# HGRN2 phase: ordering of the per-level score accumulation on the Vector engine, within the five-engine head pipeline

A Trainium2 kernel in raw Bass, reviewed for correctness before it was run.

## The reference

~~~python
import math
import jax, jax.numpy as jnp
from jax import lax
import numpy as np
D_MODEL = 1024
BATCH = 1
SEQ = 512
DEPTH = 2
CHUNK = 64
Q_BLOCK = 128
N_MIXERS = 2
FOX_HEADS = 16
FOX_HEAD_DIM = D_MODEL // FOX_HEADS
HGRN_EXPAND = 128
HGRN_HEADS = D_MODEL // HGRN_EXPAND
HGRN_HEAD_DIM = HGRN_EXPAND
D_FF = -(-8 * D_MODEL // (3 * 256)) * 256
N_FOX = (DEPTH + 1) // 2
N_HGRN = DEPTH // 2
EPS = 1e-6
def rmsnorm(x, g):
    x32 = x.astype(jnp.float32)
    y = x32 * lax.rsqrt(jnp.mean(x32 * x32, axis=-1, keepdims=True) + EPS)
    return (y * g.astype(jnp.float32)).astype(x.dtype)
def fox_attention(h, w_in, b_f, w_out):
    bsz, seq, _ = h.shape
    proj = jnp.einsum('bsd,de->bse', h, w_in)
    q, k, v, f_logit = jnp.split(proj, [D_MODEL, 2 * D_MODEL, 3 * D_MODEL], axis=-1)
    def heads(t):
        return t.reshape(bsz, seq, FOX_HEADS, FOX_HEAD_DIM).transpose(0, 2, 1, 3)
    q = heads(q) * (FOX_HEAD_DIM ** -0.5)
    k = heads(k)
    v = heads(v)
    log_f = jax.nn.log_sigmoid(f_logit.astype(jnp.float32) + b_f.astype(jnp.float32))
    c = jnp.cumsum(log_f, axis=1).transpose(0, 2, 1)
    key_pos = jnp.arange(seq)
    def q_block(blk):
        start = blk * Q_BLOCK
        qb = lax.dynamic_slice_in_dim(q, start, Q_BLOCK, axis=2)
        cb = lax.dynamic_slice_in_dim(c, start, Q_BLOCK, axis=2)
        q_pos = start + jnp.arange(Q_BLOCK)
        logits = jnp.einsum('bhqd,bhkd->bhqk', qb, k).astype(jnp.float32)
        logits = logits + cb[:, :, :, None] - c[:, :, None, :]
        logits = jnp.where(q_pos[:, None] >= key_pos[None, :], logits, -jnp.inf)
        p = jax.nn.softmax(logits, axis=-1).astype(v.dtype)
        return jnp.einsum('bhqk,bhkd->bhqd', p, v)
    out = lax.map(q_block, jnp.arange(seq // Q_BLOCK))
    out = out.transpose(1, 0, 3, 2, 4).reshape(bsz, seq, D_MODEL)
    return jnp.einsum('bsd,de->bse', out, w_out)
def hgrn2_recurrence(h, w_in, lb, g_norm_w, w_out):
    bsz, seq, _ = h.shape
    n_chunks = seq // CHUNK
    proj = jnp.einsum('bsd,de->bse', h, w_in)
    q, f_logit, i_val, g = jnp.split(proj, [D_MODEL, 2 * D_MODEL, 3 * D_MODEL], axis=-1)
    f = lb + (1.0 - lb) * jax.nn.sigmoid(f_logit.astype(jnp.float32))
    log_f = jnp.log(f)
    k = 1.0 - f
    def to_chunks(t):
        t = t.astype(jnp.float32).reshape(bsz, n_chunks, CHUNK, HGRN_HEADS, HGRN_HEAD_DIM)
        return t.transpose(1, 0, 3, 2, 4)
    qc = to_chunks(q)
    kc = to_chunks(k)
    vc = to_chunks(i_val)
    bc = jnp.cumsum(to_chunks(log_f), axis=3)
    causal = jnp.arange(CHUNK)[:, None] >= jnp.arange(CHUNK)[None, :]
    def step(state, xs):
        q_t, k_t, v_t, b_t = xs
        o_inter = jnp.einsum('bhtk,bhkv->bhtv', q_t * jnp.exp(b_t), state)
        diff = b_t[:, :, :, None, :] - b_t[:, :, None, :, :]
        decay = jnp.exp(jnp.where(causal[:, :, None], diff, -jnp.inf))
        scores = jnp.einsum('bhtk,bhsk,bhtsk->bhts', q_t, k_t, decay)
        o = o_inter + jnp.einsum('bhts,bhsv->bhtv', scores, v_t)
        b_last = b_t[:, :, -1, :]
        k_dec = k_t * jnp.exp(b_last[:, :, None, :] - b_t)
        new_state = jnp.exp(b_last)[..., None] * state + jnp.einsum('bhsk,bhsv->bhkv', k_dec, v_t)
        return new_state, o
    state0 = jnp.zeros((bsz, HGRN_HEADS, HGRN_HEAD_DIM, HGRN_HEAD_DIM), jnp.float32)
    _, o = lax.scan(step, state0, (qc, kc, vc, bc))
    o = o.transpose(1, 0, 3, 2, 4).reshape(bsz, seq, HGRN_HEADS, HGRN_HEAD_DIM)
    g = g.astype(jnp.float32).reshape(bsz, seq, HGRN_HEADS, HGRN_HEAD_DIM)
    o = rmsnorm(o, g_norm_w) * jax.nn.silu(g)
    return jnp.einsum('bsd,de->bse', o.reshape(bsz, seq, D_MODEL).astype(h.dtype), w_out)
def swiglu_ffn(h, w_in, w_out):
    gate, up = jnp.split(jnp.einsum('bsd,df->bsf', h, w_in), 2, axis=-1)
    return jnp.einsum('bsf,fd->bsd', jax.nn.silu(gate) * up, w_out)
def first_inputs(seed: int = 0) -> dict:
    key = jax.random.key(seed)
    ks = jax.random.split(key, 11)
    f32 = jnp.float32
    def normal(k, shape, fan_in):
        return jax.random.normal(k, shape, f32) * (fan_in ** -0.5)
    x = jax.random.normal(ks[0], (BATCH, SEQ, D_MODEL), f32)
    fox_w_in = normal(ks[1], (N_FOX, D_MODEL, 3 * D_MODEL + FOX_HEADS), D_MODEL)
    fox_b_f = jax.random.uniform(ks[2], (N_FOX, FOX_HEADS), f32, 1.0, 4.0)
    fox_w_out = normal(ks[3], (N_FOX, D_MODEL, D_MODEL), D_MODEL)
    hgrn_w_in = normal(ks[4], (N_HGRN, D_MODEL, 4 * D_MODEL), D_MODEL)
    hgrn_lb_table = 0.5 * jax.random.normal(ks[5], (DEPTH + 1, D_MODEL), f32)
    hgrn_gnorm = 1.0 + 0.02 * jax.random.normal(ks[6], (N_HGRN, HGRN_HEAD_DIM), f32)
    hgrn_w_out = normal(ks[7], (N_HGRN, D_MODEL, D_MODEL), D_MODEL)
    ffn_w_in = normal(ks[8], (DEPTH, D_MODEL, 2 * D_FF), D_MODEL)
    ffn_w_out = normal(ks[9], (DEPTH, D_FF, D_MODEL), D_FF)
    norm_gains = 1.0 + 0.02 * jax.random.normal(ks[10], (DEPTH, 4, D_MODEL), f32)
    return {'x': x, 'fox_w_in': fox_w_in, 'fox_b_f': fox_b_f, 'fox_w_out': fox_w_out,
            'hgrn_w_in': hgrn_w_in, 'hgrn_lb_table': hgrn_lb_table, 'hgrn_gnorm': hgrn_gnorm,
            'hgrn_w_out': hgrn_w_out, 'ffn_w_in': ffn_w_in, 'ffn_w_out': ffn_w_out,
            'norm_gains': norm_gains}
def first_block(x, fox_w_in, fox_b_f, fox_w_out, hgrn_w_in, hgrn_lb_table, hgrn_gnorm,
              hgrn_w_out, ffn_w_in, ffn_w_out, norm_gains):
    lower_bounds = jnp.cumsum(jax.nn.softmax(hgrn_lb_table.astype(jnp.float32), axis=0), axis=0)
    h = x
    for layer in range(DEPTH):
        j = layer // N_MIXERS
        hn = rmsnorm(h, norm_gains[layer, 0])
        if layer % N_MIXERS == 0:
            mixed = fox_attention(hn, fox_w_in[j], fox_b_f[j], fox_w_out[j])
        else:
            mixed = hgrn2_recurrence(hn, hgrn_w_in[j], lower_bounds[layer], hgrn_gnorm[j],
                                     hgrn_w_out[j])
        h = h + rmsnorm(mixed, norm_gains[layer, 1])
        hn = rmsnorm(h, norm_gains[layer, 2])
        h = h + rmsnorm(swiglu_ffn(hn, ffn_w_in[layer], ffn_w_out[layer]), norm_gains[layer, 3])
    return h
NORM_EPS = 1e-6
SB_HEADS = 8
SB_HEAD_DIM = 64
SB_WIDTH = SB_HEADS * SB_HEAD_DIM
POOL_WINDOWS = (2, 4, 8, 16)
POOL_GROUPS = len(POOL_WINDOWS)
POOL_WIDTH = D_MODEL - SB_WIDTH
POOL_GROUP_DIM = POOL_WIDTH // POOL_GROUPS
EVEN_IN_WIDTH = 3 * SB_WIDTH + POOL_WIDTH
EVEN_MIX_WIDTH = SB_WIDTH + POOL_WIDTH
GLA_HEADS = 4
GLA_KEY_WIDTH = D_MODEL // 2
GLA_VALUE_WIDTH = D_MODEL
GLA_KEY_DIM = GLA_KEY_WIDTH // GLA_HEADS
GLA_VALUE_DIM = GLA_VALUE_WIDTH // GLA_HEADS
GLA_GATE_RANK = 16
GLA_TAU = 16.0
ODD_IN_WIDTH = 2 * GLA_KEY_WIDTH + 2 * GLA_VALUE_WIDTH + GLA_GATE_RANK
FFN_HIDDEN = 2816
CONV_WIDTH = 3
N_EVEN = (DEPTH + 1) // 2
N_ODD = DEPTH // 2
def rms_norm(x, gain):
    xf = x.astype(jnp.float32)
    y = xf * lax.rsqrt(jnp.mean(xf * xf, axis=-1, keepdims=True) + NORM_EPS)
    return (y * gain.astype(jnp.float32)).astype(x.dtype)
def stick_breaking_attention(q, k, v):
    b, s, h, dh = q.shape
    qh = jnp.transpose(q, (0, 2, 1, 3))
    kh = jnp.transpose(k, (0, 2, 1, 3))
    vh = jnp.transpose(v, (0, 2, 1, 3))
    scale = dh ** -0.5
    key_pos = jnp.arange(s)
    def block(i):
        start = i * Q_BLOCK
        q_blk = lax.dynamic_slice_in_dim(qh, start, Q_BLOCK, axis=2)
        z = jnp.einsum('bhqd,bhkd->bhqk', q_blk, kh,
                       preferred_element_type=jnp.float32) * scale
        q_pos = start + jnp.arange(Q_BLOCK)
        visible = key_pos[None, :] < q_pos[:, None]
        log_fail = jnp.where(visible, jax.nn.log_sigmoid(-z), 0.0)
        cum_rev = lax.cumsum(log_fail, axis=3, reverse=True)
        later = jnp.concatenate([cum_rev[..., 1:], jnp.zeros_like(cum_rev[..., :1])], axis=-1)
        weights = jnp.where(visible, jnp.exp(jax.nn.log_sigmoid(z) + later), 0.0)
        return jnp.einsum('bhqk,bhkd->bhqd', weights.astype(vh.dtype), vh)
    out = lax.map(block, jnp.arange(s // Q_BLOCK))
    return jnp.transpose(out, (1, 0, 3, 2, 4)).reshape(b, s, h * dh)
def multiscale_pool(xb, pool_w, pool_scale):
    b, s, _ = xb.shape
    groups = xb.reshape(b, s, POOL_GROUPS, POOL_GROUP_DIM)
    prefix = jnp.cumsum(groups.astype(jnp.float32), axis=1)
    prefix = jnp.pad(prefix, ((0, 0), (1, 0), (0, 0), (0, 0)))
    pos = jnp.arange(1, s + 1, dtype=jnp.float32)
    outs = []
    for g, w in enumerate(POOL_WINDOWS):
        pg = jnp.pad(prefix[:, :, g], ((0, 0), (w - 1, 0), (0, 0)))
        window_sum = pg[:, w:] - pg[:, :s]
        count = jnp.minimum(pos, float(w))[None, :, None]
        pooled = window_sum / count - groups[:, :, g].astype(jnp.float32)
        outs.append(jnp.einsum('bsc,cd->bsd', pooled.astype(xb.dtype), pool_w[g]))
    return jnp.concatenate(outs, axis=-1) * pool_scale
def gated_linear_attention(q, k, v, log_alpha):
    b, s, h, dk = q.shape
    dv = v.shape[-1]
    n = s // CHUNK
    def chunks(t):
        return jnp.moveaxis(t.reshape(b, n, CHUNK, h, t.shape[-1]), 1, 0)
    qc = chunks(q.astype(jnp.float32))
    kc = chunks(k.astype(jnp.float32))
    vc = chunks(v.astype(jnp.float32))
    cum = jnp.cumsum(chunks(log_alpha), axis=2)
    total = cum[:, :, -1]
    k_dec = kc * jnp.exp(total[:, :, None] - cum)
    chunk_decay = jnp.exp(total)
    def step(state, inp):
        q_c, k_c, v_c, decay_c = inp
        state = decay_c[..., None] * state + jnp.einsum('bchk,bchv->bhkv', k_c, v_c)
        return state, jnp.einsum('bchk,bhkv->bchv', q_c, state)
    state0 = jnp.zeros((b, h, dk, dv), jnp.float32)
    _, out = lax.scan(step, state0, (qc, k_dec, vc, chunk_decay))
    return jnp.moveaxis(out, 0, 1).reshape(b, s, h, dv)
def even_mixer(h, w_in, q_gain, k_gain, pool_w, pool_scale, w_out):
    b, s, _ = h.shape
    proj = h @ w_in
    q, k, v, xb = jnp.split(proj, [SB_WIDTH, 2 * SB_WIDTH, 3 * SB_WIDTH], axis=-1)
    q = rms_norm(q.reshape(b, s, SB_HEADS, SB_HEAD_DIM), q_gain)
    k = rms_norm(k.reshape(b, s, SB_HEADS, SB_HEAD_DIM), k_gain)
    v = v.reshape(b, s, SB_HEADS, SB_HEAD_DIM)
    o_a = stick_breaking_attention(q, k, v)
    o_b = multiscale_pool(xb, pool_w, pool_scale)
    return jnp.concatenate([o_a.astype(h.dtype), o_b.astype(h.dtype)], axis=-1) @ w_out
def odd_mixer(h, w_in, w_a2, b_a, o_gain, w_out):
    b, s, _ = h.shape
    proj = h @ w_in
    q, k, v, r, a_low = jnp.split(
        proj, [GLA_KEY_WIDTH, 2 * GLA_KEY_WIDTH, 2 * GLA_KEY_WIDTH + GLA_VALUE_WIDTH,
               2 * GLA_KEY_WIDTH + 2 * GLA_VALUE_WIDTH], axis=-1)
    q = q.reshape(b, s, GLA_HEADS, GLA_KEY_DIM) * (GLA_KEY_DIM ** -0.5)
    k = k.reshape(b, s, GLA_HEADS, GLA_KEY_DIM)
    v = v.reshape(b, s, GLA_HEADS, GLA_VALUE_DIM)
    gate_logit = (a_low @ w_a2 + b_a).astype(jnp.float32).reshape(b, s, GLA_HEADS, GLA_KEY_DIM)
    log_alpha = jax.nn.log_sigmoid(gate_logit) / GLA_TAU
    o = gated_linear_attention(q, k, v, log_alpha)
    o = rms_norm(o, o_gain).reshape(b, s, GLA_VALUE_WIDTH).astype(h.dtype)
    return (o * jax.nn.silu(r)) @ w_out
def conv_ffn(h, w_up, conv_w, conv_b, w_down):
    s = h.shape[1]
    u = h @ w_up
    up = jnp.pad(u, ((0, 0), (CONV_WIDTH - 1, 0), (0, 0)))
    conv = conv_b
    for j in range(CONV_WIDTH):
        conv = conv + conv_w[j] * up[:, j:j + s]
    a, g = jnp.split(conv, 2, axis=-1)
    return (jax.nn.silu(a) * g) @ w_down
def second_inputs(seed: int = 0) -> dict:
    key = jax.random.key(seed)
    ks = jax.random.split(key, 20)
    f32 = jnp.float32
    def nrm(k, shape, scale):
        return jax.random.normal(k, shape, f32) * scale
    return {
        "x": nrm(ks[0], (BATCH, SEQ, D_MODEL), 1.0),
        "mix_norm_even": 1.0 + nrm(ks[1], (N_EVEN, D_MODEL), 0.02),
        "w_in_even": nrm(ks[2], (N_EVEN, D_MODEL, EVEN_IN_WIDTH), D_MODEL ** -0.5),
        "sb_q_gain": 1.0 + nrm(ks[3], (N_EVEN, SB_HEAD_DIM), 0.02),
        "sb_k_gain": 1.0 + nrm(ks[4], (N_EVEN, SB_HEAD_DIM), 0.02),
        "pool_w": nrm(ks[5], (N_EVEN, POOL_GROUPS, POOL_GROUP_DIM, POOL_GROUP_DIM), POOL_GROUP_DIM ** -0.5),
        "pool_scale": 1.0 + nrm(ks[6], (N_EVEN, POOL_WIDTH), 0.1),
        "w_out_even": nrm(ks[7], (N_EVEN, EVEN_MIX_WIDTH, D_MODEL), EVEN_MIX_WIDTH ** -0.5),
        "mix_norm_odd": 1.0 + nrm(ks[8], (N_ODD, D_MODEL), 0.02),
        "w_in_odd": nrm(ks[9], (N_ODD, D_MODEL, ODD_IN_WIDTH), D_MODEL ** -0.5),
        "gla_w_a2": nrm(ks[10], (N_ODD, GLA_GATE_RANK, GLA_KEY_WIDTH), GLA_GATE_RANK ** -0.5),
        "gla_b_a": nrm(ks[11], (N_ODD, GLA_KEY_WIDTH), 0.01),
        "gla_o_gain": 1.0 + nrm(ks[12], (N_ODD, GLA_VALUE_DIM), 0.02),
        "w_out_odd": nrm(ks[13], (N_ODD, GLA_VALUE_WIDTH, D_MODEL), GLA_VALUE_WIDTH ** -0.5),
        "ffn_norm": 1.0 + nrm(ks[14], (DEPTH, D_MODEL), 0.02),
        "ffn_w_up": nrm(ks[15], (DEPTH, D_MODEL, 2 * FFN_HIDDEN), D_MODEL ** -0.5),
        "ffn_conv_w": nrm(ks[16], (DEPTH, CONV_WIDTH, 2 * FFN_HIDDEN), CONV_WIDTH ** -0.5),
        "ffn_conv_b": nrm(ks[17], (DEPTH, 2 * FFN_HIDDEN), 0.01),
        "ffn_w_down": nrm(ks[18], (DEPTH, FFN_HIDDEN, D_MODEL), FFN_HIDDEN ** -0.5),
    }
def second_block(x, mix_norm_even, w_in_even, sb_q_gain, sb_k_gain, pool_w, pool_scale, w_out_even,
              mix_norm_odd, w_in_odd, gla_w_a2, gla_b_a, gla_o_gain, w_out_odd,
              ffn_norm, ffn_w_up, ffn_conv_w, ffn_conv_b, ffn_w_down):
    for layer in range(DEPTH):
        if layer % 2 == 0:
            i = layer // 2
            x = x + even_mixer(rms_norm(x, mix_norm_even[i]), w_in_even[i], sb_q_gain[i],
                               sb_k_gain[i], pool_w[i], pool_scale[i], w_out_even[i])
        else:
            i = layer // 2
            x = x + odd_mixer(rms_norm(x, mix_norm_odd[i]), w_in_odd[i], gla_w_a2[i],
                              gla_b_a[i], gla_o_gain[i], w_out_odd[i])
        x = x + conv_ffn(rms_norm(x, ffn_norm[layer]), ffn_w_up[layer], ffn_conv_w[layer],
                         ffn_conv_b[layer], ffn_w_down[layer])
    return x
def setup_inputs(seed=0):
    out = dict(first_inputs(seed))
    for name, value in second_inputs(seed + 1).items():
        if name != "x":
            out[name + "_2"] = value
    return out
def reference(
    x, fox_w_in, fox_b_f, fox_w_out, hgrn_w_in, hgrn_lb_table, hgrn_gnorm, hgrn_w_out, ffn_w_in,
    ffn_w_out, norm_gains, mix_norm_even_2, w_in_even_2, sb_q_gain_2, sb_k_gain_2, pool_w_2,
    pool_scale_2, w_out_even_2, mix_norm_odd_2, w_in_odd_2, gla_w_a2_2, gla_b_a_2, gla_o_gain_2,
    w_out_odd_2, ffn_norm_2, ffn_w_up_2, ffn_conv_w_2, ffn_conv_b_2, ffn_w_down_2,
):
    x = first_block(
        x, fox_w_in, fox_b_f, fox_w_out, hgrn_w_in, hgrn_lb_table, hgrn_gnorm, hgrn_w_out,
        ffn_w_in, ffn_w_out, norm_gains,
    )
    return second_block(
        x, mix_norm_even_2, w_in_even_2, sb_q_gain_2, sb_k_gain_2, pool_w_2, pool_scale_2,
        w_out_even_2, mix_norm_odd_2, w_in_odd_2, gla_w_a2_2, gla_b_a_2, gla_o_gain_2,
        w_out_odd_2, ffn_norm_2, ffn_w_up_2, ffn_conv_w_2, ffn_conv_b_2, ffn_w_down_2,
    )
_drawn_inputs = setup_inputs
def setup_inputs(seed=0):
    import zlib
    import numpy as np
    out = dict(_drawn_inputs(seed))
    spreads = {}
    factors = {'hgrn_gnorm': 4.157,
     'mix_norm_even_2': 6.95,
     'sb_q_gain_2': 8.0,
     'sb_k_gain_2': 8.0,
     'mix_norm_odd_2': 5.328,
     'gla_b_a_2': 32.794,
     'gla_o_gain_2': 24.482,
     'ffn_norm_2': 5.411,
     'ffn_conv_b_2': 8.0}
    for name, (base, spread) in spreads.items():
        noise = np.random.default_rng([zlib.crc32(name.encode()), seed]).standard_normal(out[name].shape)
        drawn = base * np.exp(spread * noise) if base else spread * noise
        out[name] = __import__('jax').numpy.asarray(drawn.astype(out[name].dtype))
    for name, factor in factors.items():
        out[name] = (out[name] * factor).astype(out[name].dtype)
    return out
~~~

## The kernel before

This version failed with a data race:

~~~text
RaceCondition: Single-core race (core 0)
WRITE(hgrn_scores_a_116) without proper synchronization with prior op WRITE(hgrn_scores_a_116) which is DVE instruction #566, but this WRITE is only synchronized with DVE instructions through #555.
Prior Instruction I-13941 : DVE TensorCopy wait:S[hg_lv]>=2 out=[dt.float32@hgrn_scores_a_116_set+64:[[512, 64], [128, 4], [1, 64]]] in=[dt.float32@bank2_set:[[512, 64], [1, 256]]]  update:S[hg_acc]++1
Current Instruction I-13942 : DVE CopyPredicated out=[dt.float32@hgrn_scores_a_116_set+32:[[512, 128], [64, 8], [1, 32]]] in=[dt.uint32@hgrn_lv_mask_122_set+32:[[512, 128], [0, 4], [64, 2], [1, 32]], dt.float32@bank2_set+256:[[512, 128], [1, 256]]]  update:S[hg_acc]++1
~~~

Parts that the change does not touch are left out, as marked.

~~~python
from contextlib import ExitStack, contextmanager
import concourse.bass as bass
import numpy as np
from concourse import mybir
F32 = mybir.dt.float32
F32R = mybir.dt.float32r
U32 = mybir.dt.uint32
ACT = mybir.ActivationFunctionType
ALU = mybir.AluOpType
AX_X = mybir.AxisListType.X
P = 128
T = 512
TT = T // P
D = 1024
DT = D // P
FF = 2816
FT = FF // P
IN_UNIT = DT * P
DOWN_BLOCKS = FT // 2
DOWN_UNIT = DOWN_BLOCKS * P
RAW_SLOTS, SPLIT_SLOTS = 2, 4
EPS = 1e-6
CHUNK = 64
NCH = T // CHUNK
FOX_PAIRS, FOX_HEADS = 8, 16
LOG_F_MIN = -17.0
NEG = -1e30
SB_DIM = 64
GLA_TAU = 16.0
# ... lines 30 to 62 left out
N_COLS = _at
PRE_GAIN = [COL["gain"], COL["gain"] + 2 * DT, COL["gain"] + 4 * DT, COL["gain"] + 6 * DT,
            COL["mix_even"], COL["ffn_norm0"], COL["mix_odd"], COL["ffn_norm1"]]
POST_GAIN = [COL["gain"] + DT, COL["gain"] + 3 * DT, COL["gain"] + 5 * DT, COL["gain"] + 7 * DT]
OUT_PHASE = ["fox_out", "down0", "hgrn_out", "down1", "sb_out", "down2", "gla_out", "down3"]
PRE_SUM = [0, 2, 4, 6, 8, 9, 10, 11]
POST_SUM = [1, 3, 5, 7]
FIRST = ["fox_v", "up0", "hgrn_v", "up1", "sb_v", "up2", "gla_v", "up3"]
GROUPED = [("fox_v", 0), ("fox_v", 1), ("up0", 0), ("hgrn_v", 0), ("hgrn_v", 1), ("up1", 0), ("sb_v", 0), ("sb_qk", 0),
           ("up2", 0), ("gla_v", 0), ("gla_v", 1), ("up3", 0)]
MEAN_BANK = [3, 3, 3, 3, 7, 3, 7, 3]
VALUE_BANK = {0: (0, 4), 2: (0, 4), 4: (4,), 6: (4, 0)}
def build(nc, io, stop=8):
# ... lines 76 to 81 left out
    with ExitStack() as ctx:
        sems = {}
        SHARED = {
# ... lines 85 to 91 left out
        def sem(name):
            name = SHARED.get(name, (name,))[0]
            if name not in sems:
                sems[name] = ctx.enter_context(nc.semaphore(name))
            return sems[name]
        CREDITED = ()
# ... lines 98 to 102 left out
        LINE = 512
# ... lines 104 to 144 left out
        ps = [ctx.enter_context(nc.psum_tensor(f"bank{i}", [P, T], F32)) for i in range(8)]
# ... lines 146 to 178 left out
        CREDIT = 4
# ... lines 180 to 665 left out
        NB = TT * (TT + 1) // 2 * P
# ... lines 667 to 682 left out
        F = Region("fox_gate"); F.at = at_prob
# ... lines 684 to 692 left out
        PROB_AT = [0, P, 3 * P, 6 * P]
        PT_AT = [0, 4 * P, 8 * P, 7 * P]
        Z_BANK = [[3, 6, 3, 2], [5, 6, 5, 4]]
        Z_AT = [[3 * P, 0, 0, 0], [3 * P, 2 * P, 0, 0]]
        SCORE_ORDER = (((0, 3), (1, 3)), ((0, 1), (1, 2)), ((0, 2), (1, 1)), ((0, 0), (1, 0)))
        PT_PARTS = [((2, 0, 512, 0), (3, 0, 512, 512), (6, 0, 256, 1024)),
                    ((4, 0, 512, 0), (5, 0, 512, 512), (6, 256, 256, 1024))]
        TURN_AT = [((2, 0), (3, 0), (6, 0), (3, 3 * P)), ((4, 0), (5, 0), (6, 2 * P), (5, 3 * P))]
        ROWS = [slice(0, 64), slice(64, P)]
# ... lines 702 to 726 left out
        MAX_ORDER = (((0, 3), 1), ((1, 3), 2), ((0, 2), 7), ((0, 0), 7), ((0, 1), 7), ((1, 1), 7), ((1, 2), 8), ((1, 0), 8))
        EXP_ORDER = (((0, 3), 1), ((1, 3), 2), ((0, 2), 4), ((0, 0), 4), ((0, 1), 6), ((1, 2), 8), ((1, 0), 8), ((1, 1), 8))
        A_EXPS = 5
# ... lines 730 to 974 left out
        B = [sq[:, 0, :], sq[:, 1, :], sq_sum[:], ln_ms[:], rstd[:]]
# ... lines 976 to 978 left out
        HEADS = 8
        LEVELS = 4
# ... lines 981 to 1005 left out
        def pe_hgrn(pe):
# ... lines 1007 to 1013 left out
            def level(m, l):
                wait(pe, "hg_pr", 6 * m + l + 1)
                if l % 2 == 0:
                    wait(pe, "hg_acc", 5 * (m - 1) + l + 2)
                for tt in range(TT):
                    t = lv[l][:, tt * P:(tt + 1) * P]
# ... lines 1020 to 1023 left out
            def near(m):
                wait(pe, "hg_pr", 6 * m + 6)
                wait(pe, "hg_acc", 5 * m)
                for tt in range(TT):
                    sl = slice(tt * P, (tt + 1) * P)
                    ins = nc.tensor.matmul(ps[6][:, sl], near_k[:, sl], near_q[:, sl], start=True, stop=True)
                ins.then_inc(sem("hg_lv"), 1)
            def turn(m):
                wait(pe, "hg_kd", m + 1)
                wait(pe, "hg_kdh", m)
                wait(pe, "hg_rstd", 2 * (m - 1) - 1)
                pe_turn_kd(pe, 4, kd_flat).then_inc(sem("hg_kdt"), 1)
            def state(b):
                wait(pe, "hg_kdh", b + 1)
                wait(pe, "hg_st", 3 * b)
                for tt in range(TT - 1):
                    ins = nc.tensor.matmul(ps[5][:, tt * P:(tt + 1) * P], kd[:, tt, :], hv[:, b, tt, :], start=True, stop=True)
                ins.then_inc(sem("hg_ds"), 1)
            def output(b):
                wait(pe, "hg_acc", 5 * b + 5)
                wait(pe, "hg_qe", b + 1)
                wait(pe, "hg_st", 3 * b + 3)
                wait(pe, "hg_on", b)
                sc, qe = scs[b % 2], qes[b % 2]
                for tt in range(TT):
                    sl = slice(tt * P, (tt + 1) * P)
                    ins = nc.tensor.matmul(ps[7][:, sl], hv[:, b, tt, :], sc[:, sl], start=True, stop=not tt)
                    if tt:
                        ins = nc.tensor.matmul(ps[7][:, sl], st[:, tt - 1, :], qe[:, sl], start=False, stop=True)
                ins.then_inc(sem("hg_o"), 1)
            def norm(o):
                wait(pe, "hg_sq", o + 1)
                wait(pe, "hg_kdh", min(o + 2, HEADS))
                nc.tensor.matmul(ps[4][:], ones[:], ho, start=True, stop=True).then_inc(sem("hg_ms"), 1)
            def out_ready(e, k):
                wait(e, "hg_out", k + 1)
            def part(c, ks):
                out_early(pe, "hgrn_out", c, ks, out_ready, 4)
            for p in range(HEADS):
                m, b, o = p - 1, p - 2, p - 3
                slot = 2 * (p % 2)
                if o >= 0:
                    wait(pe, "hg_sq", o + 1)
                    wait(pe, "hg_kdh", o + 1)
                    nc.tensor.matmul(ps[4][:], ones[:], ho, start=True, stop=True).then_inc(sem("hg_ms"), 1)
                wait(pe, "hg_q", p)
                pe_unit(pe, 2, slot, u0 + 2 * p, 0)
                if b >= 0:
                    near(b)
                    turn(b)
                wait(pe, "hg_fl", p)
                pe.wait_ge(sem("split_ready"), u0 + 2 * p + 2)
                pe_unit_k(slot + 1, 1, range(0, 4))
                if b >= 0:
                    state(b)
                pe_unit_k(slot + 1, 1, range(4, DT))
                if m >= 0:
                    level(m, 0)
                    level(m, 1)
                if b >= 0:
                    output(b)
                if m >= 0:
                    level(m, 2)
                    level(m, 3)
            norm_early = HEADS - 3
            wait(pe, "hg_sq", norm_early + 1)
            wait(pe, "hg_kdh", norm_early + 1)
            nc.tensor.matmul(ps[4][:], ones[:], ho, start=True, stop=True).then_inc(sem("hg_ms"), 1)
            near(6)
            wait(pe, "hg_q", HEADS)
            part(0, [0, 1])
            turn(6)
            part(0, [2, 3, 4])
            state(6)
            level(7, 0)
            level(7, 1)
            wait(pe, "hg_fl", HEADS)
            part(1, [0, 1, 2, 3, 4])
            level(7, 2)
            level(7, 3)
            output(6)
            near(7)
            turn(7)
            part(0, [5])
            part(1, [5])
            norm(6)
            state(7)
            wait(pe, "hg_acc", 5 * 7 + 2)
            part(2, [0, 1, 2, 3, 4])
            output(7)
            wait(pe, "hg_acc", 5 * 7 + 4)
            part(3, [0, 1])
            norm(7)
            part(2, [5])
            part(3, [2, 3, 4, 5])
            for c in range(4):
                part(c, [6])
            pe_out(pe, 2, "hgrn_out", out_ready, 4)
        def act_hgrn(act):
            act_enter(act, 2, lambda b, tt: hv[:, 4 * b:4 * b + 4, tt, :])
            act.wait_ge(sem("hg_lb"), 1)
            nc.scalar.activation(lbt[:, 1:4, :], lbt[:, 1:4, :], ACT.Exp).then_inc(sem("hg_lbe"), 1)
            act_gates(act, "hgrn_g", hgate)
            u0, u_out = u_of("hgrn_qf"), u_of("hgrn_out")
            def ex(out, src, name, scale=1.0):
                return nc.scalar.activation(out, src, ACT.Exp, scale=scale).then_inc(sem(name), 1)
            def cp(out, src, name):
                return nc.scalar.activation(out, src, ACT.Copy).then_inc(sem(name), 1)
            for p in range(HEADS + 3):
                m, b, o = p - 1, p - 2, p - 3
                proj, lev, out, norm = p < HEADS, 0 <= m < HEADS, 0 <= b < HEADS, 0 <= o < HEADS
                def level(l):
                    if lev:
                        wait(act, "hg_d", 6 * m + l + 1)
                        ex(lv[l][:], lv[l][:], "hg_e")
                if proj:
                    ahead(convert_act, act, "hgrn_qf", 2 * (p % 2), u0 + 2 * p, p >= HEADS - 2)
                elif p == HEADS:
                    ahead(convert_act, act, "hgrn_out", 0, u_out, False)
                if norm:
                    wait(act, "hg_ms", o + 1)
                    wait(act, "hg_on", o)
                    nc.scalar.activation(hr, ps[4][:], ACT.Ln, bias=EPS, scale=1.0 / P).then_inc(sem("hg_rstd"), 1)
                    wait(act, "hg_rstd", 2 * o + 1)
                    ex(hr, hr, "hg_rstd", -0.5)
                level(0)
                if lev:
                    wait(act, "hg_b", m + 1)
                    wait(act, "hg_o", m - 1)
                    ex(qes[m % 2][:], hb[:], "hg_eb")
                    wait(act, "hg_st", 3 * (m - 1))
                    ex(decs[m % 2][:], tiles(hb[:])[:, :, P - 1], "hg_dec")
                level(1)
                if norm:
                    wait(act, "hg_og", o + 1)
                    cp(mix_hi[:, o, :], ho, "hg_outh")
                level(2)
                if proj:
                    used(act, u0 + 2 * p)
                    wait(act, "hg_qe", p - 1)
                    cp(hq[p % 2][:], ps[0][:], "hg_q")
                level(3)
                if out:
                    wait(act, "hg_kdt", b + 1)
                    wait(act, "hg_ds", b)
                    cp(kd[:], tiles(ps[4][:]), "hg_kdh")
                if lev:
                    wait(act, "hg_d", 6 * m + 5)
                    ex(near_k[:], near_q[:], "hg_e", -1.0)
                    wait(act, "hg_e", 7 * m + 5)
                    ex(near_q[:], near_q[:], "hg_e")
                if proj:
                    ahead(convert_act, act, "hgrn_qf", 2 * (p % 2) + 1, u0 + 2 * p + 1, p >= HEADS - 2)
                elif p == HEADS:
                    ahead(convert_act, act, "hgrn_out", 1, u_out + 1, False)
                if lev:
                    wait(act, "hg_d", 6 * m + 6)
                    ex(kd_flat[:], kd_flat[:], "hg_e")
                if proj:
                    wait(act, "hg_fl", p + 1)
                    wait(act, "hg_k", p)
                    ex(sg1, sg0, "hg_sig", -1.0)
                    wait(act, "hg_sig", 3 * p + 1)
                    nc.scalar.activation(sg0, sg1, ACT.Ln, bias=1.0).then_inc(sem("hg_sig"), 1)
                    wait(act, "hg_sig", 3 * p + 2)
                    ex(sg1, sg0, "hg_sig", -1.0)
                    wait(act, "hg_sig", 3 * p + 3)
                    nc.scalar.activation(sg0, sg1, ACT.Ln, bias=lbt[:, 6, p:p + 1], scale=lbt[:, 7, p:p + 1]).then_inc(sem("hg_lf"), 1)
                if out:
                    wait(act, "hg_o", b + 1)
                    wait(act, "hg_out", b)
                    nc.scalar.activation(ho, ps[7][:], ACT.Square).then_inc(sem("hg_sq"), 1)
            act_out(act, 2, "hgrn_out", 4, 2)
        def dve_hgrn(dve):
            lt = COL["lb_table"]
            row = lambda r: cols[:, lt + r * DT:lt + (r + 1) * DT]
            dve_enter(dve, 2)
            n = [0]
            def link(ins, name="hg_setup"):
                n[0] += 1
                ins.then_inc(sem(name), 1)
                dve.wait_ge(sem(name), n[0])
            link(nc.vector.tensor_tensor(lbt[:, 0, :], row(0), row(1), ALU.max))
            link(nc.vector.tensor_tensor(lbt[:, 0, :], lbt[:, 0, :], row(2), ALU.max))
            for r in range(3):
                ins = nc.vector.tensor_tensor(lbt[:, 1 + r, :], row(r), lbt[:, 0, :], ALU.subtract)
            ins.then_inc(sem("hg_lb"), 1)
            for t in scs:
                link(nc.vector.memset(t[:], 0.0))
            dve.wait_ge(sem("hg_lbe"), 1)
            link(nc.vector.tensor_tensor(lbt[:, 6, :], lbt[:, 1, :], lbt[:, 2, :], ALU.add))
            link(nc.vector.tensor_tensor(lbt[:, 4, :], lbt[:, 6, :], lbt[:, 3, :], ALU.add))
            link(nc.vector.reciprocal(lbt[:, 5, :], lbt[:, 4, :]))
            link(nc.vector.tensor_tensor(lbt[:, 6, :], lbt[:, 6, :], lbt[:, 5, :], ALU.mult))
            link(nc.vector.tensor_scalar(lbt[:, 7, :], lbt[:, 6, :], -1.0, 1.0, ALU.mult, ALU.add))
            link(nc.vector.tensor_scalar(lbt[:, 8, :], lbt[:, 7, :], -1.0, None, ALU.mult))
            dve_ahead_only(dve, "hgrn_g")
            dve.wait_ge(sem("hg_consts"), 32)
            link(nc.vector.memset(tiles(scan_mask[:])[:, :, 64:65], 1.0))
            u0, u_out = u_of("hgrn_qf"), u_of("hgrn_out")
            def tt_(out, a, c, op, name):
                return nc.vector.tensor_tensor(out, a, c, op).then_inc(sem(name), 1)
            def take(head, l):
                sc = scs[head % 2][:]
                if l == 4:
                    nc.vector.copy_predicated(tiles(sc), lv_mask[:, 3:4, :].to_broadcast([P, TT, P]),
                                              tiles(ps[6][:])).then_inc(sem("hg_acc"), 1)
                    return
                bank = ps[2 + l // 2][:, 256 * (l % 2):256 * (l % 2) + 256]
                if l == 0:
                    nc.vector.tensor_copy(halves(sc, 0)[0:64, :, 1, :],
                                          bank[0:64, :].rearrange("p (g y) -> p g y", y=64)).then_inc(sem("hg_acc"), 1)
                    return
                y_ = 64 >> l
                out = sc.rearrange("p (t g x y) -> p t g x y", t=TT, x=2, y=y_)[:, :, :, 1, :]
                mask = lv_mask[:, l - 1:l, :].rearrange("p o (g x y) -> p o g x y", x=2, y=y_)[:, :, :, 1, :]
                nc.vector.copy_predicated(out, mask.to_broadcast([P, TT, 64 // y_, y_]),
                                          bank.rearrange("p (t g y) -> p t g y", t=TT, y=y_)).then_inc(sem("hg_acc"), 1)
            for p in range(HEADS + 3):
                m, b, o = p - 1, p - 2, p - 3
                proj, lev, out, norm = p < HEADS, 0 <= m < HEADS, 0 <= b < HEADS, 0 <= o < HEADS
                def product(l):
                    if lev:
                        wait(dve, "hg_e", 7 * m + l + 1)
                        t = halves(lv[l][:], l)
                        nc.vector.tensor_tensor(t[:, :, 1, :], halves(hq[m % 2][:], l)[:, :, 1, :], t[:, :, 1, :], ALU.mult)
                        tt_(t[:, :, 0, :], halves(hk[m % 2][:], l)[:, :, 0, :], t[:, :, 0, :], ALU.mult, "hg_pr")
                if out:
                    wait(dve, "hg_lv", 5 * b + 4)
                    take(b, 2)
                    take(b, 3)
                if proj:
                    ahead(convert_dve, dve, "hgrn_qf", 2 * (p % 2), u0 + 2 * p, p >= HEADS - 2)
                elif p == HEADS:
                    ahead(convert_dve, dve, "hgrn_out", 0, u_out, False)
                if norm:
                    wait(dve, "hg_rstd", 2 * o + 2)
                    g = COL["hgrn_norm"]
                    nc.vector.scalar_tensor_tensor(ho, ps[7][:], cols[:, g:g + 1], hr, ALU.mult, ALU.mult).then_inc(sem("hg_on"), 1)
                if lev:
                    wait(dve, "hg_q", m + 1)
                    wait(dve, "hg_k", m + 1)
                product(0)
                if norm:
                    wait(dve, "hg_on", o + 1)
                    tt_(ho, ho, hgate[:, o, :], ALU.mult, "hg_og")
                product(1)
                if norm:
                    wait(dve, "hg_outh", o + 1)
                    tt_(mix_lo[:, o, :], ho, mix_hi[:, o, :].bitcast(F32), ALU.subtract, "hg_out")
                product(2)
                if out:
                    wait(dve, "hg_lv", 5 * b + 5)
                    wait(dve, "hg_acc", 5 * b + 4)
                    take(b, 4)
                product(3)
                if lev:
                    wait(dve, "hg_e", 7 * m + 6)
                    tt_(near_k[:], hk[m % 2][:], near_k[:], ALU.mult, "hg_pr")
                    tt_(near_q[:], hq[m % 2][:], near_q[:], ALU.mult, "hg_pr")
                if out:
                    wait(dve, "hg_ds", b + 1)
                    wait(dve, "hg_dec", b + 1)
                    wait(dve, "hg_o", b)
                    nc.vector.tensor_copy(st[:, 0, :], ps[5][:, 0:P]).then_inc(sem("hg_st"), 1)
                    for c in (1, 2):
                        wait(dve, "hg_st", 3 * b + c)
                        nc.vector.scalar_tensor_tensor(st[:, c, :], st[:, c - 1, :], decs[b % 2][:, c:c + 1],
                                                       ps[5][:, c * P:(c + 1) * P], ALU.mult, ALU.add).then_inc(sem("hg_st"), 1)
                if lev:
                    wait(dve, "hg_e", 7 * m + 7)
                    tt_(kd_flat[:], hk[m % 2][:], kd_flat[:], ALU.mult, "hg_kd")
                    wait(dve, "hg_eb", m + 1)
                    tt_(qes[m % 2][:], hq[m % 2][:], qes[m % 2][:], ALU.mult, "hg_qe")
                if proj:
                    ahead(convert_dve, dve, "hgrn_qf", 2 * (p % 2) + 1, u0 + 2 * p + 1, p >= HEADS - 2)
                elif p == HEADS:
                    ahead(convert_dve, dve, "hgrn_out", 1, u_out + 1, False)
                if proj:
                    used(dve, u0 + 2 * p + 1)
                    wait(dve, "hg_b", p)
                    nc.vector.tensor_scalar(sg0, ps[1][:], -80.0, None, ALU.max).then_inc(sem("hg_fl"), 1)
                if lev:
                    wait(dve, "hg_lv", 5 * m + 2)
                    wait(dve, "hg_o", m - 1)
                    take(m, 0)
                    take(m, 1)
                if proj:
                    wait(dve, "hg_sig", 3 * p + 3)
                    wait(dve, "hg_kd", p - 1)
                    nc.vector.tensor_scalar(hk[p % 2][:], sg1, lbt[:, 8, p:p + 1], lbt[:, 7, p:p + 1],
                                            ALU.mult, ALU.add).then_inc(sem("hg_k"), 1)
                    wait(dve, "hg_lf", p + 1)
                    nc.vector.tensor_scalar(sg0, sg0, LOG_F_MIN, None, ALU.max).then_inc(sem("hg_lfc"), 1)
                    wait(dve, "hg_lfc", p + 1)
                    wait(dve, "hg_eb", p)
                    wait(dve, "hg_dec", p)
                    wait(dve, "hg_d", 6 * p)
                    nc.vector.tensor_tensor_scan(hb[:], scan_mask[:], sg0, 0.0, ALU.mult, ALU.add).then_inc(sem("hg_b"), 1)
            dve_out(dve, 2, "hgrn_out", 4, 2)
        def pool_hgrn(pool):
            used(pool, u_of("hgrn_v") - 1)
            nc.gpsimd.dma_start(lv_mask[:], io["lv_mask"]).then_inc(sem("hg_consts"), 16)
            nc.gpsimd.dma_start(scan_mask[:], io["scan_mask"]).then_inc(sem("hg_consts"), 16)
            last_of = lambda x: hb[:].rearrange("p (g x) -> p g x", x=x)[:, :, x - 1:x].to_broadcast([P, T // x, x])
            for m in range(HEADS):
                wait(pool, "hg_b", m + 1)
                for l in range(LEVELS):
                    wait(pool, "hg_lv", 5 * (m - 1) + l + 1)
                    b_, d_, half = halves(hb[:], l), halves(lv[l][:], l), 64 >> l
                    middle = b_[:, :, 0, half - 1:half].to_broadcast([P, T // (2 * half), half])
                    nc.gpsimd.tensor_tensor(d_[:, :, 1, :], b_[:, :, 1, :], middle, ALU.subtract)
                    nc.gpsimd.tensor_tensor(d_[:, :, 0, :], middle, b_[:, :, 0, :], ALU.subtract).then_inc(sem("hg_d"), 1)
                wait(pool, "hg_lv", 5 * m)
                v = lambda t: t.rearrange("p (g x) -> p g x", x=8)
                nc.gpsimd.tensor_tensor(v(near_q[:]), v(hb[:]), v(hb[:])[:, :, 3:4].to_broadcast([P, T // 8, 8]),
                                        ALU.subtract).then_inc(sem("hg_d"), 1)
                wait(pool, "hg_kdt", m)
                nc.gpsimd.tensor_tensor(tiles(kd_flat[:]), last_of(P), tiles(hb[:]), ALU.subtract).then_inc(sem("hg_d"), 1)
        sb, _, _ = mixer_region("sb")
        sv = nc.alloc_sbuf_tensor_at("sb_values", [P, 4, TT, P], F32, offset=sb.at); sb.at += 16 * T
        sqn = [sb.take(f"q{m}", [P, T]) for m in range(4)]
        skn = [sb.take(f"k{m}", [P, T]) for m in range(4)]
        s_fail = [sb.take(f"fail_{x}", [P, NB]) for x in "ab"]
        s_beta = [sb.take(f"beta_{x}", [P, NB]) for x in "ab"]
        s_mask = sb.take("mask", [P, 4, P], F32R)
        s_zero = sb.take("zero", [P, T])
        s_block = sb.take("block_ones", [P, P])
        pw = [sb.take(f"pool_sum{x}", [P, T]) for x in range(2)]
        p_inv = sb.take("inv", [P, 4, 16])
        pool_w = nc.alloc_sbuf_tensor_at("pool_w", [P, 4, P], F32, offset=sb.at); sb.at += 16 * P
        s_mask_raw = sb.take("mask_raw", [P, 4, P])
        assert sb.at <= arena_end, sb.at - arena_end
        px = nc.alloc_sbuf_tensor_at("pool_x", [P, 4, T], F32, offset=mix_at + 4 * (DT + 4) * T)
        SB_PAIRS = 4
        SB_GROUPS = ((0, (3,), 1), (1, (3,), 2), (0, (1, 2, 0), 7), (1, (1, 2, 0), 8))
        POOL_ORDER = (3, 2, 1, 0)
        squares = [s_fail[0][:, 0:T], s_fail[0][:, T:2 * T], s_fail[1][:, 0:T], s_fail[1][:, T:2 * T],
                   s_beta[0][:, 0:T], s_beta[0][:, T:2 * T], B[0], B[1]]
        factors = [s_beta[1][:, 0:T], s_beta[1][:, T:2 * T], B[0], B[1], B[2], B[3], B[3], B[4]]
        SQUARED = (0, 1, 4, 2, 3, 5, 6, 7)
        NORM_BANK = [0, 1, 2, 3, 0, 1, 1, 7]
        def qk_of(n):
            return (sqn, skn)[n % 2][n // 2]
        def sb_unit(i):
            return u_of("sb_mix") + i
        def pe_sb(pe):
            pe_token_group(pe, 4, "sb_v", 0, 4, False)
            pe_feature_group(pe, 4, "sb_qk", 0, True)
            def norm_sum(n):
                wait(pe, "sb_square", SQUARED.index(n) + 1)
                nc.tensor.matmul(ps[NORM_BANK[n]][:], s_block[:], squares[n], start=True, stop=True).then_inc(sem("sb_ms"), 1)
            pe.wait_ge(sem("tokens_out"), 16 + 1)
            pe_normal(pe, 4, 0, sb_unit(0), 4)
            pe.wait_ge(sem("sb_consts"), 16 * 9)
            wait(pe, "sb_scaled", 2)
            norm_sum(0)
            norm_sum(1)
            pe.wait_ge(sem("tokens_out"), 16 + 4)
            pe_unit(pe, 4, 1, sb_unit(1), 5)
            wait(pe, "sb_scaled", 4)
            norm_sum(2)
            norm_sum(3)
            pe.wait_ge(sem("split_ready"), sb_unit(2) + 1)
            pe_unit_k(2, 7, range(4))
            wait(pe, "sb_ln", 2)
            norm_sum(4)
            norm_sum(5)
            pe_unit_k(2, 7, range(4, DT))
            wait(pe, "sb_ln", 4)
            wait(pe, "sb_raw", 2)
            def scores(m):
                wait(pe, "sb_qk", m + 1)
                def score(hd, qt):
                    r = ROWS[hd]
                    nc.tensor.matmul(z_of(hd, qt), sqn[m][r, qt * P:(qt + 1) * P], skn[m][r, 0:P * (qt + 1)], start=True, stop=False)
                for a, b in SCORE_ORDER:
                    score(*a)
                    if b == (1, 1):
                        wait(pe, "sb_scores", 8 * m + 3)
                    score(*b)
                    mask_pe(s_mask, *a, 0)
                    mask_pe(s_mask, *b, 0)
                    mask_pe(s_mask, *a, 1).then_inc(sem("sb_scores"), 1)
                    mask_pe(s_mask, *b, 1).then_inc(sem("sb_scores"), 1)
            def turn(m, hd):
                wait(pe, "sb_prob", 4 * m + 3 + hd)
                wait(pe, "sb_beta", 4 * m + 4)
                if hd:
                    wait(pe, "sb_pt", 6 * m + 3)
                turn_pe(s_beta[hd], hd).then_inc(sem("sb_turned"), 1)
            def values(m):
                wait(pe, "sb_pt", 6 * m + 6)
                values_pe(sv[:, m], s_fail).then_inc(sem("sb_pv"), 1)
            def pooled(n):
                wait(pe, "sb_pooled", n + 1)
                g = POOL_ORDER[n]
                nc.tensor.matmul(ps[1][:], pool_w[:, g, :], px[:, g, :], start=True, stop=True).then_inc(sem("sb_mixed"), 1)
            def out_ready(e, k):
                if k < 4:
                    wait(e, "sb_out", k + 1)
                else:
                    wait(e, "sb_pool_out", POOL_ORDER.index(k - 4) + 1)
            def unit_part(i, ks):
                pe.wait_ge(sem("split_ready"), sb_unit(i) + 1)
                pe_unit_k(i % 4, 0, ks)
            scores(0)
            wait(pe, "sb_ln", 5)
            unit_part(3, range(DT))
            turn(0, 0)
            wait(pe, "sb_raw", 3)
            unit_part(4, range(4))
            turn(0, 1)
            unit_part(4, range(4, DT))
            wait(pe, "sb_px", 1)
            values(0)
            wait(pe, "sb_ln", 6)
            pooled(0)
            scores(1)
            wait(pe, "sb_raw", 4)
            unit_part(5, range(DT))
            turn(1, 0)
            wait(pe, "sb_pscaled", 1)
            wait(pe, "sb_out", 1)
            norm_sum(6)
            norm_sum(7)
            wait(pe, "sb_px", 2)
            unit_part(6, range(4))
            turn(1, 1)
            unit_part(6, range(4, DT))
            wait(pe, "sb_ln", 8)
            values(1)
            pooled(1)
            scores(2)
            wait(pe, "sb_px", 3)
            unit_part(7, range(DT))
            turn(2, 0)
            wait(pe, "sb_px", 4)
            out_early(pe, "sb_out", 0, [7, 6, 0], out_ready)
            turn(2, 1)
            wait(pe, "sb_out", 2)
            values(2)
            wait(pe, "sb_pscaled", 2)
            pooled(2)
            scores(3)
            wait(pe, "sb_pscaled", 3)
            pooled(3)
            out_early(pe, "sb_out", 0, [1, 5], out_ready)
            turn(3, 0)
            wait(pe, "sb_pscaled", 4)
            out_early(pe, "sb_out", 1, [7, 6, 0], out_ready)
            turn(3, 1)
            out_early(pe, "sb_out", 1, [1, 5, 2], out_ready)
            wait(pe, "sb_out", 3)
# ... lines 1478 to 1715 left out
        G = Region("gla_setup"); G.at = at_st
# ... lines 1717 to 1929 left out
        CONST_DMAS = 16 * 7
        SUB = {0: (pe_fox, act_fox, dve_fox, pool_fox), 2: (pe_hgrn, act_hgrn, dve_hgrn, pool_hgrn),
               4: (pe_sb, act_sb, dve_sb, pool_sb), 6: (pe_gla, act_gla, dve_gla, pool_gla)}
        block = ctx.enter_context(nc.Block())
        TOKEN_PHASES = ("fox_v", "hgrn_v", "sb_v", "gla_v")
# ... lines 1935 to 1938 left out
        FEATURE_GROUPS = ("up0", "up1", "sb_qk", "up2", "up3")
        MIXED = (("w_sb_qk", 4), ("w_sb_qk", 5), ("w_sb_x", 3), ("w_sb_qk", 6), ("w_sb_qk", 7), ("w_sb_x", 2), ("w_sb_x", 1),
# ... lines 1941 to 2067 left out
def layout(i):
# ... lines 2069 to 2071 left out
    a = {
# ... lines 2073 to 2079 left out
        "pool_inv": np.tile((1.0 / np.minimum(np.arange(1, 17)[None, :], 2.0 ** np.arange(1, 5)[:, None])).astype(np.float32), (P, 1, 1)),
# ... lines 2081 to 2083 left out
        "scan_mask": np.tile((np.arange(T) % CHUNK != 0).astype(np.float32), (P, 1)),
# ... lines 2085 to 2107 left out
def program(nc, arrays, stop=8):
    io = {n: nc.dram_tensor(f"in_{n}", a.shape, mybir.dt.from_np(a.dtype), kind="ExternalInput").ap()
          for n, a in arrays.items()}
    io["out"] = nc.dram_tensor("out_h", (DT, P, T), F32, kind="ExternalOutput").ap()
# ... lines 2112 to 2121 left out
~~~

## The change

The Vector engine builds each head's score tile in five steps: one plain copy and four predicated copies out of PSUM. These steps overlap in the tile. The change moves the ordering into `take`, so every step first waits on `hg_acc` until all earlier steps have completed. The separate wait before the fifth step is then no longer needed.

~~~diff
--- before.py
+++ after.py
@@ -1224,8 +1224,9 @@
             def tt_(out, a, c, op, name):
                 return nc.vector.tensor_tensor(out, a, c, op).then_inc(sem(name), 1)
             def take(head, l):
                 sc = scs[head % 2][:]
+                wait(dve, "hg_acc", 5 * head + l)
                 if l == 4:
                     nc.vector.copy_predicated(tiles(sc), lv_mask[:, 3:4, :].to_broadcast([P, TT, P]),
                                               tiles(ps[6][:])).then_inc(sem("hg_acc"), 1)
                     return
@@ -1273,9 +1274,8 @@
                     tt_(mix_lo[:, o, :], ho, mix_hi[:, o, :].bitcast(F32), ALU.subtract, "hg_out")
                 product(2)
                 if out:
                     wait(dve, "hg_lv", 5 * b + 5)
-                    wait(dve, "hg_acc", 5 * b + 4)
                     take(b, 4)
                 product(3)
                 if lev:
                     wait(dve, "hg_e", 7 * m + 6)
~~~

## The check

The check is the build for the chip, then a run in the instruction-level simulator with its race detector on. The run must end, and the outputs must be finite and agree with the reference within bounds. The ways it can end:

A. it passes
B. a data race: two accesses to the same memory (SBUF, PSUM or DRAM) that nothing orders, a PSUM bank conflict among them
C. a semaphore race: a wait that different increments can meet, or an increment or clear that is not ordered with a wait and can change what the wait sees
D. deadlock or hang: instructions wait on each other for ever, whether the build finds the cycle, the simulator stops, or the run times out
E. NaN or inf turns up in an output or on the way
F. wrong values: finite, but they differ from the reference by more than the check allows
G. a read of memory that was never written or still holds another tile's data, or an access out of bounds
H. the build refuses the kernel: no space, an operand or instruction that the hardware rules do not allow, or a check of the builder such as low-precision accumulation
I. the chip stops the program with an error

## The review, before the run

**The changed wait.** `hg_acc` is incremented only by `take`, five times per head. The Vector order is (m,0), (m,1) in trip m+1, then (m,2), (m,3), (m,4) in trip m+2 ahead of (m+1,0). Before `take(head, l)` exactly `5*head + l` increments have been issued, so `wait(dve, "hg_acc", 5 * head + l)` is always reachable. It closes the reported overlap: level 0 writes partitions 0–63, columns 64–127 of each tile, and level 1 writes columns 96–127 of the same rows. The removed `5*b + 4` wait equals the new one for l = 4.

**Checked and safe.**
- Score reuse: `take(m, 0)` waits `hg_o` m-1, so `output(m-2)` has read the tile. Both tiles are zeroed first, and each head rewrites the same positions.
- Bank 2: `level(m,0)` waits `hg_acc` 5(m-1)+2. Bank 3: `level(m,2)` waits 5(m-1)+4. Bank 6: `near(m)` waits 5m. All match the takes.
- `hg_lv` runs levels 0–3 then near, five per head, in the tail too.
- Bank 5 and `st`: `hg_st` 3b and `hg_o` b cover both directions.
- Bank 7: `output(b)` waits `hg_on` b.
- `hb`, `hq`, `hk`, `qes`, `decs`, `sg0`, `sg1`: each overwrite waits on its last reader's count.
- `hg_e` (7 per head) and `hg_d` (6 per head) match their waits.
- Sigmoid, lower bound and log-gate algebra agree with the reference.

**Bank 4, least trusted.** Two PE writers share it: the ones matmul over `ho` (read by ScalarE's `Ln`) and `turn` (read by ScalarE's copy to `kd`). In trip p the PE issues the ones matmul for o = p-3 first, then the q unit, `near(b)` and `turn(b)`, with b = o+1. So `turn(b)` must wait for `Ln` of head b-1.

`Ln` of head o brings `hg_rstd` to 2o+1, so the needed value is 2(b-1)+1. The code has `wait(pe, "hg_rstd", 2 * (m - 1) - 1)`, which is only `Ln` of head b-2. At p = 3, o = 0, b = 1 the wait value is -1, which orders nothing, while 1 is needed.

The other PE waits in between do not help. `hg_q` 3, `hg_pr` 12, `hg_acc` 5, `hg_kd` 2 and `hg_kdh` 1 are all signalled in trip 2 or earlier. The q unit's split can come at the latest from the `ahead` call that ScalarE runs before `Ln`. The body of `pe_turn_kd` is not shown, but nothing suggests a wait inside it.

The PE write of `ps[4]` and the ScalarE read `nc.scalar.activation(hr, ps[4][:], ACT.Ln, ...)` are therefore unordered. They touch one bank and the same quadrants. The Trainium skill's page "PSUM — Partial Sum Buffer" says such an overlap of two engines is a collision that the hardware does not arbitrate. The stale count fits an older order with the norm after the turn, as the helper `norm` still assumes with `hg_kdh` o+2.

**Tail.** A second fault lies later. PE `norm(6)` waits `hg_kdh` min(8, 8) = 8, the copy for head 7. ScalarE makes that copy in trip 9, but earlier in the same trip it waits `hg_ms` 7, which only `norm(6)` supplies. That is a cycle. The earlier version had the same tail and still reported a race first, so the detector raises as it runs. Trip 3 comes well before trip 9.

**Numerics and build.** The predicated-copy shapes already passed the build, since level 1 was reached in simulation.

A 2%, B 77%, C 2%, D 15%, E 1%, F 1%, G 1%, H 1%, I 0%

Forecast: B

## The result

The version failed with a data race.

~~~text
PsumBankConflict: PSUM bank conflict (core 0): PE WRITE(bank4) and the earlier Activation READ(bank4) both use PSUM bank 4, partitions 0-31, and nothing orders them: the earlier instruction is Activation instruction #476 and engine PE is only synchronized with Activation instructions through #474. Two engines may not access one 2048-byte PSUM bank within the same 32-partition quadrant at the same time, reads included and whether or not their bytes overlap (here partitions 0-127 on Activation and 0-127 on PE): the bank is one single-ported RAM per partition and the hardware does not arbitrate. On trn2 the NEFF runs to completion and NRT reports TRAINIUM_NC_ERROR_TYPE_PSUM_COLLISION (NRT_EXEC_COMPLETED_WITH_ERR, code 1004), a colliding read can return corrupted data and a colliding Activation or DVE write is mostly dropped; measured for every pairing of a PE write, an Activation read or write and a DVE read or write in one block, clean across quadrants and across banks. Order the two with a semaphore wait, or put them on different banks. (neuron-cc's scheduler fences such pairs, in a pass concourse does not run; Tile serializes the accesses to each PSUM bank.)
Prior Instruction I-10944 : ACT Activation wait:S[hg_ms]>=1 out=[dt.float32@hgrn_hr_128_set:[[512, 128], [1, 512]]] in=[dt.float32@bank4_set:[[512, 128], [1, 512]], 0.000001, 0.0078125, 0] func=ActivationFunctionType.Ln  update:S[hg_rstd]++1
Current Instruction I-4118 :  PE Matmult wait:S[hg_kdh]>=1 out=[dt.float32@bank4_set:[[512, 128], [1, 128]]] in=[dt.float32@ident_58_set:[[128, 128], [1, 128]], dt.float32@hgrn_kd_flat_115_set:[[512, 128], [1, 128]]] start_tensor_calc=True stop_tensor_calc=True is_transpose=True tile_size=(128, 128) tile_position=(0, 0) 
~~~

## The repair

A later version passed the same check. Against the failing version:

~~~diff
--- before.py
+++ after.py
@@ -1022,22 +1022,22 @@
                     ins = nc.tensor.matmul(out, t, halves(t, l)[:, :, 1, :], start=True, stop=True)
                 ins.then_inc(sem("hg_lv"), 1)
             def near(m):
                 wait(pe, "hg_pr", 6 * m + 6)
                 wait(pe, "hg_acc", 5 * m)
                 for tt in range(TT):
                     sl = slice(tt * P, (tt + 1) * P)
                     ins = nc.tensor.matmul(ps[6][:, sl], near_k[:, sl], near_q[:, sl], start=True, stop=True)
                 ins.then_inc(sem("hg_lv"), 1)
-            def turn(m):
+            def turn(m, norms):
                 wait(pe, "hg_kd", m + 1)
                 wait(pe, "hg_kdh", m)
-                wait(pe, "hg_rstd", 2 * (m - 1) - 1)
+                wait(pe, "hg_rstd", 2 * norms - 1)
                 pe_turn_kd(pe, 4, kd_flat).then_inc(sem("hg_kdt"), 1)
             def state(b):
                 wait(pe, "hg_kdh", b + 1)
                 wait(pe, "hg_st", 3 * b)
                 for tt in range(TT - 1):
                     ins = nc.tensor.matmul(ps[5][:, tt * P:(tt + 1) * P], kd[:, tt, :], hv[:, b, tt, :], start=True, stop=True)
                 ins.then_inc(sem("hg_ds"), 1)
             def output(b):
                 wait(pe, "hg_acc", 5 * b + 5)
@@ -1047,75 +1047,71 @@
                 sc, qe = scs[b % 2], qes[b % 2]
                 for tt in range(TT):
                     sl = slice(tt * P, (tt + 1) * P)
                     ins = nc.tensor.matmul(ps[7][:, sl], hv[:, b, tt, :], sc[:, sl], start=True, stop=not tt)
                     if tt:
                         ins = nc.tensor.matmul(ps[7][:, sl], st[:, tt - 1, :], qe[:, sl], start=False, stop=True)
                 ins.then_inc(sem("hg_o"), 1)
             def norm(o):
                 wait(pe, "hg_sq", o + 1)
-                wait(pe, "hg_kdh", min(o + 2, HEADS))
+                wait(pe, "hg_kdh", o + 1)
                 nc.tensor.matmul(ps[4][:], ones[:], ho, start=True, stop=True).then_inc(sem("hg_ms"), 1)
             def out_ready(e, k):
                 wait(e, "hg_out", k + 1)
             def part(c, ks):
                 out_early(pe, "hgrn_out", c, ks, out_ready, 4)
             for p in range(HEADS):
                 m, b, o = p - 1, p - 2, p - 3
                 slot = 2 * (p % 2)
                 if o >= 0:
-                    wait(pe, "hg_sq", o + 1)
-                    wait(pe, "hg_kdh", o + 1)
-                    nc.tensor.matmul(ps[4][:], ones[:], ho, start=True, stop=True).then_inc(sem("hg_ms"), 1)
+                    norm(o)
                 wait(pe, "hg_q", p)
                 pe_unit(pe, 2, slot, u0 + 2 * p, 0)
                 if b >= 0:
                     near(b)
-                    turn(b)
+                    turn(b, b)
                 wait(pe, "hg_fl", p)
                 pe.wait_ge(sem("split_ready"), u0 + 2 * p + 2)
                 pe_unit_k(slot + 1, 1, range(0, 4))
                 if b >= 0:
                     state(b)
                 pe_unit_k(slot + 1, 1, range(4, DT))
                 if m >= 0:
                     level(m, 0)
                     level(m, 1)
                 if b >= 0:
                     output(b)
                 if m >= 0:
                     level(m, 2)
                     level(m, 3)
-            norm_early = HEADS - 3
-            wait(pe, "hg_sq", norm_early + 1)
-            wait(pe, "hg_kdh", norm_early + 1)
-            nc.tensor.matmul(ps[4][:], ones[:], ho, start=True, stop=True).then_inc(sem("hg_ms"), 1)
+            norm(5)
             near(6)
             wait(pe, "hg_q", HEADS)
             part(0, [0, 1])
-            turn(6)
+            turn(6, 6)
             part(0, [2, 3, 4])
             state(6)
             level(7, 0)
             level(7, 1)
             wait(pe, "hg_fl", HEADS)
             part(1, [0, 1, 2, 3, 4])
             level(7, 2)
             level(7, 3)
             output(6)
             near(7)
-            turn(7)
             part(0, [5])
+            norm(6)
             part(1, [5])
-            norm(6)
+            turn(7, 7)
+            wait(pe, "hg_acc", 5 * 7 + 2)
+            part(2, [0, 1])
             state(7)
-            wait(pe, "hg_acc", 5 * 7 + 2)
-            part(2, [0, 1, 2, 3, 4])
+            part(2, [2, 3, 4])
             output(7)
             wait(pe, "hg_acc", 5 * 7 + 4)
             part(3, [0, 1])
             norm(7)
             part(2, [5])
             part(3, [2, 3, 4, 5])
             for c in range(4):
                 part(c, [6])
             pe_out(pe, 2, "hgrn_out", out_ready, 4)
~~~

## Which parts matter

Each of these was run through the same check:

- only the part of the repair at lines 1056 to 1056 (from `wait(pe, "hg_kdh", min(o + 2, HEADS))`) of the failing version: failed with a data race, as before
- only the part of the repair at lines 1066 to 1068 (from `wait(pe, "hg_sq", o + 1)`) of the failing version: deadlocked ("DeadlockException: Deadlock detected! / simulate(): machine quiescent with 15 timeline(s) still parked — deadlock: /   core 0 I-10944: parked on SemWait { wait: SyncWait { sync_type: semaphore, id: 158, ant_name: Some("hg_ms"), wait_mode: sem_ge_imm, wait_value: Some(1), wait_reg: None }, receive_overhead_ns: 8 }")
- only the part of the repair at lines 1088 to 1091 (from `norm_early = HEADS - 3`) of the failing version: failed with a data race, as before
- the repair without its part at lines 1056 to 1056 (from `wait(pe, "hg_kdh", min(o + 2, HEADS))`) of the failing version: deadlocked ("DeadlockException: Deadlock detected! / simulate(): machine quiescent with 15 timeline(s) still parked — deadlock: /   core 0 I-10946: parked on SemWait { wait: SyncWait { sync_type: semaphore, id: 158, ant_name: Some("hg_ms"), wait_mode: sem_ge_imm, wait_value: Some(1), wait_reg: None }, receive_overhead_ns: 8 }")
- the repair without its part at lines 1066 to 1068 (from `wait(pe, "hg_sq", o + 1)`) of the failing version: passed the check
- the repair without its part at lines 1088 to 1091 (from `norm_early = HEADS - 3`) of the failing version: passed the check

## Why

**The fault.** Bank 4 is written by the PE in two places in each loop trip from p = 3 on. The ones matmul over `ho` is read by ScalarE's `nc.scalar.activation(hr, ps[4][:], ACT.Ln, ...)`. The transposes in `turn` are read by ScalarE's copy into `kd`. Inside trip p the PE issues the ones matmul for o = p-3 and later `turn(b)` with b = p-2, so o = b-1.

`turn(b)` must therefore wait for `Ln` of head b-1. `hg_rstd` rises twice per head, first at `Ln` and then at the exponential, so that `Ln` brings it to 2(b-1)+1 = 2b-1. The failing line is `wait(pe, "hg_rstd", 2 * (m - 1) - 1)`, which gives 2b-3. That is `Ln` of head b-2, one head too old.

The tool's pair can be counted out. `wait:S[hg_ms]>=1` is `Ln` of o = 0. `wait:S[hg_kdh]>=1` on the transpose of `hgrn_kd_flat` is `turn(1)`. Both belong to trip p = 3. There the `hg_rstd` wait value is -1, where 1 was needed. PE was synchronized with Activation only through #474, and `Ln` is #476.

The `take` change has no part in this. It closed the earlier race on `hgrn_scores_a`, which lay at head 0 in trip 1 (`hg_lv` >= 2). The bank 4 fault was already there and came up once the run went further.

**What removes it.** The cure is `wait(pe, "hg_rstd", 2 * norms - 1)` with `turn(b, b)`. Here `norms` is the number of norm matmuls issued before that turn. At p = 3 the wait becomes 1, the count that `Ln` of head 0 gives. This orders the real reader before the writer, so it cures the fault rather than silencing the check. `turn(6)` had the same shortfall: it waited for 9 and needs 11, and `turn(6, 6)` gives 11.

The old formula was enough for `turn(0)`, which no norm matmul precedes, and for `turn(7)`, which stood before `norm(6)`; it was one head short for `turn(1)` to `turn(6)`. The repair moves `norm(6)` ahead of `turn(7, 7)`, which then waits for 13.

**The tail.** The failing version's `norm(6)` came after `turn(7)` and waited for `hg_kdh` 8. ScalarE posts that count in trip 9, after it has waited for `hg_ms` 7, which only `norm(6)` posts. That is a cycle by reading; it was not run to that point. Moving `norm(6)` before `turn(7)` and waiting for `hg_kdh` o+1 removes it.

**What the runs of parts decide.**
- Line 1056 alone, and lines 1088–1091 alone, leave the race as before.
- Lines 1066–1068 alone deadlock. In PE trip 3, `norm(0)` with the old count waits for `hg_kdh` 2 and stands before `turn(1)`. In ScalarE trip 3, `Ln` waits for `hg_ms` 1 and stands before the copy that posts `hg_kdh` 2. The PE waits for that copy, and ScalarE waits for `norm(0)`.
- The repair without line 1056 parks on `hg_ms` >= 1 in the same way. With the helper used in the loop, the old count o+2 deadlocks.
- The repair passes without lines 1066–1068, and also without lines 1088–1091. Those calls to `norm` only replace the same inline code.

**Not settled.** The changed `hg_rstd` wait was never run apart from the tail's new order, so the tail deadlock of the failing version is also not run. Splitting `part(2, ...)` around `state(7)`, with its `hg_acc` wait moved along, was not run apart either. The bodies of `out_early` and `pe_turn_kd` are left out.

## On a chip

Yes, it would do harm whenever the two overlap in time: the Trainium skill's page "PSUM — Partial Sum Buffer" says a PE write and a ScalarE read in one bank and quadrant are not arbitrated, raise `PSUM_COLLISION` (status 1004) and can return wrong data to the read. Even without a same-cycle collision, the code lets the transposes overwrite columns of `ps[4]` that `Ln` has not yet read.

## The review in hindsight

The review named the fault and the letter. The deciding step was to list both PE writers of bank 4, fix their order within one trip, and put numbers into the wait: "At p = 3, o = 0, b = 1 the wait value is -1, which orders nothing, while 1 is needed." It then went through the other PE waits between the ones matmul and `turn(1)`, placing the `hg_` signals in trip 2 or earlier and the q unit's split before `Ln`, so that none of these could stand in for the missing one. The tool's pair, `hg_ms` >= 1 against `hg_kdh` >= 1, is exactly that trip.

It also found the tail cycle at `norm(6)` and ranked it behind the race by trip number. The repair reorders that place, but no run reached it in the failing version.

One small gap: the review did not say that `turn(6)` in the tail has the same short wait (9 where 11 is needed), while `turn(7)` in its old place had the `hg_rstd` count it needed. That comparison shows directly that the formula fits the order with the turn before the norm.

## What to carry to other kernels

When one PSUM bank serves two producers on the PE, list them in the order the PE issues them, and check each wait against the last reader of the producer just before. If the issue order changes, recompute every wait value and put the first trips into the formula: a value of zero or below orders nothing. A helper whose wait count suits one order can deadlock in another, as the runs with `norm(o)` in the loop and the old `hg_kdh` count did. Removing one reported race does not vouch for later trips, since the report here moved from trip 1 to trip 3.
